# A change to a kernel

A Trainium2 kernel in raw Bass for eight cores. Each change is traced through the code before it is run; then its result is given, and at the end why.

## The inputs

From the reference program:

~~~python
D_MODEL = 1024
BATCH = 4
SEQ = 4096
DEPTH = 1
N_META = 16
CONV_WIDTH = D_MODEL
CONV_KERNEL = 31
POOL_WIDTH = D_MODEL
POOL_WINDOWS = (2, 4, 8, 16)
N_POOL_GROUPS = len(POOL_WINDOWS)
POOL_GROUP_DIM = POOL_WIDTH // N_POOL_GROUPS
N_BRANCHES = 2
D_FF = int(math.ceil(8 * D_MODEL / 3 / 256) * 256)
D_IN = 2 * CONV_WIDTH + POOL_WIDTH + N_BRANCHES * D_MODEL
RMS_EPS = 1e-6
LN_EPS = 1e-5
kernel_name = "hybrid_conv_pool_gated_encoder_block"
def setup_inputs(seed: int = 0) -> dict:
    key = jax.random.key(seed)
    ks = jax.random.split(key, 24)
    f32 = jnp.float32
    L, D = DEPTH, D_MODEL
    def nrm(k, shape, fan_in):
        return jax.random.normal(k, shape, f32) * (fan_in ** -0.5)
    def gain(k, shape):
        return 1.0 + 0.05 * jax.random.normal(k, shape, f32)
    return {
        "x": jax.random.normal(ks[0], (BATCH, SEQ, D), f32),
        "meta_tokens": jax.random.normal(ks[1], (N_META, D), f32),
        "g_mix": gain(ks[2], (L, D)),
        "w_in": nrm(ks[3], (L, D, D_IN), D),
        "b_gate": 0.02 * jax.random.normal(ks[4], (L, N_BRANCHES * D), f32),
        "w_dw": nrm(ks[5], (L, CONV_KERNEL, CONV_WIDTH), CONV_KERNEL),
        "b_dw": 0.02 * jax.random.normal(ks[6], (L, CONV_WIDTH), f32),
        "ln_g": gain(ks[7], (L, CONV_WIDTH)),
        "ln_b": 0.02 * jax.random.normal(ks[8], (L, CONV_WIDTH), f32),
        "w_conv_out": nrm(ks[9], (L, CONV_WIDTH, D), CONV_WIDTH),
        "w_pool": nrm(ks[10], (L, N_POOL_GROUPS, POOL_GROUP_DIM, POOL_GROUP_DIM), POOL_GROUP_DIM),
        "pool_scale": gain(ks[11], (L, POOL_WIDTH)),
        "w_pool_out": nrm(ks[12], (L, POOL_WIDTH, D), POOL_WIDTH),
        "w_o": nrm(ks[13], (L, D, D), D),
        "g_ffn": gain(ks[14], (L, D)),
        "w_ffn_gate": nrm(ks[15], (L, D, D_FF), D),
        "w_ffn_up": nrm(ks[16], (L, D, D_FF), D),
        "w_ffn_down": nrm(ks[17], (L, D_FF, D), D_FF),
        "g_final": gain(ks[18], (D,)),
    }
~~~

## The kernel

This version passes the check below.

~~~python
import numpy as np
import ml_dtypes
import concourse.bass as bass
import concourse.mybir as mybir
from concourse.bass_utils import run_bass_kernel_spmd
F32 = mybir.dt.float32
BF16 = mybir.dt.bfloat16
ALU = mybir.AluOpType
AF = mybir.ActivationFunctionType
D = 1024
KC = 8
SEQ = 4096
BATCH = 4
NMETA = 16
DFF = 2816
NFC = DFF // 128
NCORES = 8
TOK = 2048
TT = 1024
NT = TOK // TT
NB = TT // 512
HALO = 15
EXT = TT + 2 * HALO + 1
REPW = EXT - 3
EXTP = 1056
XROWS = TOK + 2 * HALO + 1
WINS = (2, 4, 8, 16)
RMS_EPS = 1e-6
LN_EPS = 1e-5
GRAN = 64
PSUM_G0 = 10_000_000
RING = 26
UNIT = 1024
PC_BGA, PC_BGB, PC_BDW, PC_LNG, PC_LNB, PC_PSC = 0, 8, 16, 24, 32, 40
PC_COLS = 48
P1_STEPS = ["v0", "v1", "p6", "v2", "c0", "p7", "v3", "c1", "w3", "p4", "v4", "c2", "p5", "v5", "c3", "w2",
            "p2", "v6", "c4", "p3", "v7", "c5", "w1", "p0", "c6", "p1", "c7", "w0"]
P2_STEPS = ["G0", "S", "G1", "P0", "P1", "G2", "P2", "Y0.0", "Y1.0", "Y0.1", "Y1.1"]
for _c in range(3, KC):
    P2_STEPS += [f"G{_c}", f"Y{_c - 1}.0", f"Y{_c - 1}.1", f"P{_c}"]
P2_STEPS += ["Y7.0", "Y7.1"]
def unit_order():
    names = []
    for st in P1_STEPS:
        c = st[1:]
        if st[0] == "v":
            names += [f"val{c}", f"gate{c}"]
        elif st[0] == "p":
            names.append(f"pool{c}")
        elif st[0] == "c":
            names.append(f"cl{c}")
        elif st[0] == "w":
            names.append(f"wp{c}")
    for st in P2_STEPS:
        c = st[1:].split(".")[0]
        if st[0] == "G":
            names += [f"gA{c}", f"gB{c}"]
        elif st[0] == "P":
            names.append(f"po{c}")
        elif st[0] == "Y" and f"co{c}" not in names:
            names.append(f"co{c}")
    names += [f"wo{k}" for k in range(KC)]
    for f in range(NFC):
        names += [f"fg{f}", f"fu{f}"]
    names += [f"fd{h}_{t}" for h in range(2) for t in range(NFC // 2)]
    return names
UNITS = unit_order()
NU = len(UNITS)
class Prod:
    def __init__(self, sem, inc):
        self.sem = sem
        self.inc = inc
        self.count = 0
class Rec(Prod):
    def __init__(self, name, sem, is_pe=False):
        super().__init__(sem, 1)
        self.name = name
        self.is_pe = is_pe
        self.ops = []
        self.waited = {}
class Sched:
    def __init__(self, nc):
        self.nc = nc
        self.bases = {}
        self.lw = {}
        self.rd = {}
        self.gcache = {}
    def gran(self, ap):
        name = ap.tensor.name
        if name not in self.bases:
            return ()
        key = (name, ap.offset, tuple(ap.ap), str(ap.dtype))
        g = self.gcache.get(key)
        if g is not None:
            return g
        base = self.bases[name]
        esz = mybir.dt.size(ap.dtype)
        dims = [(int(s), int(c)) for (s, c) in list(ap.ap)[1:]]
        if not dims:
            dims = [(1, 1)]
        ls, lc = dims[-1]
        outer = dims[:-1]
        span = ((lc - 1) * abs(ls) + 1) * esz if ls != 0 else esz
        offs = [int(ap.offset) * esz]
        for (s, c) in outer:
            if s == 0 or c == 1:
                continue
            offs = [o + i * s * esz for o in offs for i in range(c)]
        gs = set()
        for o in offs:
            lo = (base + o)
            hi = lo + span
            gs.update(range(lo // GRAN, (hi - 1) // GRAN + 1))
        g = frozenset(gs)
        self.gcache[key] = g
        return g
    def _deps(self, rg, wg, prod, val):
        deps = {}
        def upd(p, v):
            if deps.get(p, 0) < v:
                deps[p] = v
        lw, rd = self.lw, self.rd
        for g in rg:
            w = lw.get(g)
            if w is not None:
                upd(*w)
        for g in wg:
            w = lw.get(g)
            if w is not None:
                upd(*w)
            r = rd.get(g)
            if r:
                for p, v in r.items():
                    upd(p, v)
        for g in rg:
            r = rd.get(g)
            if r is None:
                rd[g] = {prod: val}
            else:
                r[prod] = val
        for g in wg:
            lw[g] = (prod, val)
            rd[g] = None
        return deps
    def _waits(self, rec, deps):
        for p, v in deps.items():
            if p is rec:
                if rec.is_pe:
                    continue
                assert v <= rec.count, "self-dependency on unsignaled op"
            if rec.waited.get(p, 0) >= v:
                continue
            rec.waited[p] = v
            rec.ops.append(("wait", p.sem, v))
    def _sets(self, reads, writes, xr, xw):
        rg = set(xr)
        for a in reads:
            rg.update(self.gran(a))
        wg = set(xw)
        for a in writes:
            wg.update(self.gran(a))
        return rg, wg
    def op(self, rec, fn, reads, writes, signal=True, xr=(), xw=()):
        rg, wg = self._sets(reads, writes, xr, xw)
        deps = self._deps(rg, wg, rec, rec.count + 1)
        self._waits(rec, deps)
        rec.ops.append(("ins", fn, signal))
        if signal:
            rec.count += 1
    def dma(self, rec, dsem, out_ap, in_ap, xr=(), xw=(), val=None):
        rg, wg = self._sets([in_ap], [out_ap], xr, xw)
        if val is None:
            val = dsem.count + 16
        deps = self._deps(rg, wg, dsem, val)
        self._waits(rec, deps)
        rec.ops.append(("dma", out_ap, in_ap, dsem.sem))
        dsem.count += 16
    def wait_prod(self, rec, prod):
        if prod.count > 0 and rec.waited.get(prod, 0) < prod.count:
            rec.waited[prod] = prod.count
            rec.ops.append(("wait", prod.sem, prod.count))
def replay(e, rec):
    for o in rec.ops:
        if o[0] == "wait":
            e.wait_ge(o[1], o[2])
        elif o[0] == "ins":
            r = o[1](e)
            if o[2]:
                r.then_inc(rec.sem, 1)
        else:
            e.dma_start(out=o[1], in_=o[2]).then_inc(o[3], 16)
def build_nc():
    nc = bass.Bass("TRN2", target_bir_lowering=False)
    S = Sched(nc)
    xe = nc.dram_tensor("xe", [XROWS, D], F32, kind="ExternalInput")
    wst = nc.dram_tensor("wst", [NU, 128, UNIT], F32, kind="ExternalInput")
    pc_d = nc.dram_tensor("pc", [128, PC_COLS], F32, kind="ExternalInput")
    gb_d = nc.dram_tensor("gb", [128, 3 * D], F32, kind="ExternalInput")
    id_d = nc.dram_tensor("ident", [128, 128], BF16, kind="ExternalInput")
    ic_d = nc.dram_tensor("invc", [128, 32], F32, kind="ExternalInput")
    out_d = nc.dram_tensor("out", [TOK, D], F32, kind="ExternalOutput")
    base0 = (nc.sbuf_base + 63) // 64 * 64
    top = nc.sbuf_top
    def alloc_at(name, shape, dt, off):
        t = nc.alloc_sbuf_tensor_at(name, list(shape), dt, offset=off)
        S.bases[t.name] = off
        return t
    class Area:
        def __init__(self, start, end):
            self.cur = start
            self.end = end
        def get(self, name, shape, dt):
            size = int(np.prod(shape[1:])) * mybir.dt.size(dt)
            off = self.cur
            self.cur += (size + 63) // 64 * 64
            assert self.cur <= self.end, (name, self.cur, self.end)
            return alloc_at(name, shape, dt, off)
    fix = Area(base0, top)
    ring = [fix.get(f"wr{i}", [128, UNIT], BF16) for i in range(RING)]
    uT = fix.get("uT", [128, KC, EXTP], BF16)
    gb = fix.get("gb_s", [128, 3, D], F32)
    pc = fix.get("pc_s", [128, PC_COLS], F32)
    ident = fix.get("ident_s", [128, 128], BF16)
    ones = fix.get("ones_s", [128, 128], F32)
    nhalf = fix.get("nhalf_s", [128, 16], F32)
    lnst = fix.get("lnst", [128, 32], F32)
    invc = fix.get("invc_s", [128, 32], F32)
    NST = 12
    stats = fix.get("stats", [128, NST, 16], F32)
    tmp8 = fix.get("tmp8", [128, 16], F32)
    R0 = fix.cur
    ff = Area(R0, top)
    h1 = [ff.get(f"h1_{s}", [128, D], F32) for s in range(8)]
    vT = ff.get("vT", [128, KC, TT], BF16)
    f_start = ff.cur
    fT = ff.get("fT", [128, NFC, TT], BF16)
    f_end = ff.cur
    sgf = [ff.get(f"sgf{i}", [128, 512], F32) for i in range(2)]
    s_end = ff.cur
    xt = [ff.get(f"xt{i}", [128, D], F32) for i in range(3)]
    ub = [ff.get(f"ub{i}", [128, D], BF16) for i in range(2)]
    sqj = ff.get("sqj", [128, D], BF16)
    m0 = Area(R0, f_start)
    d_sb = m0.get("d_sb", [128, KC, NB, 512], F32)
    m2T = m0.get("m2T", [128, KC, TT], BF16)
    actT = alloc_at("actT", [128, KC, NB, 1024], BF16, R0)
    m1 = Area(f_start, f_end)
    aT = [m1.get(f"aT{i}", [128, EXTP], BF16) for i in range(3)]
    rep = [m1.get(f"rep{i}", [128, 4, EXTP], BF16) for i in range(2)]
    mT = [m1.get(f"mT{i}", [128, 2, TT], BF16) for i in range(2)]
    s1 = m1.get("s1", [128, EXTP], F32)
    s2 = m1.get("s2", [128, EXTP], F32)
    psb = m1.get("psb", [128, EXTP], F32)
    m1b = Area(f_end, s_end)
    sg = [m1b.get(f"sg{i}", [128, 512], F32) for i in range(2)]
    m1c = Area(s_end, s_end + 12288)
    acc_s = m1c.get("acc_s", [128, NB, 512], F32)
    acc_q = m1c.get("acc_q", [128, NB, 512], F32)
    sq = [m1c.get(f"sq{i}", [128, 512], F32) for i in range(2)]
    m2 = Area(f_start, s_end)
    mergedT = m2.get("mergedT", [128, KC, TT], BF16)
    sgA = [m2.get(f"sgA{i}", [128, 512], F32) for i in range(6)]
    sgB = [m2.get(f"sgB{i}", [128, 512], F32) for i in range(6)]
    tn = [m2.get(f"tn{i}", [128, 512], F32) for i in range(4)]
    psum = []
    for i in range(8):
        t = nc.alloc_psum_tensor(f"ps{i}", [128, 512], F32)
        S.bases[t.name] = PSUM_G0 * GRAN + i * 2048
        psum.append(t)
    psum_bf = [p.bitcast(BF16) for p in psum]
    bank = [0]
    def nb():
        b = bank[0]
        bank[0] = (b + 1) % 8
        return b
    def sem(name):
        return nc.alloc_semaphore(name)
    PE = Rec("pe", sem("s_pe"), is_pe=True)
    ACT = Rec("act", sem("s_act"))
    DVE = Rec("dve", sem("s_dve"))
    POOL = Rec("pool", sem("s_pool"))
    SP = Rec("sp", sem("s_sp"))
    gb_sem = [Prod(sem(f"d_gb{i}"), 16) for i in range(3)]
    cst = [Prod(sem(f"d_cst{i}"), 16) for i in range(3)]
    ring_sem = [Prod(sem(f"d_wr{i}"), 16) for i in range(RING)]
    xt_sem = [Prod(sem(f"d_xt{i}"), 16) for i in range(3)]
    xh_sem = [Prod(sem(f"d_xh{i}"), 16) for i in range(8)]
    out_sem = [Prod(sem(f"d_out{i}"), 16) for i in range(8)]
    rep_sem = [Prod(sem(f"d_rep{i}"), 16) for i in range(2)]
    def pcc(col, c):
        return pc[:, col + c:col + c + 1]
    seq = [n for _ in range(NT) for n in range(NU)]
    wstate = {"next": 0, "li": 0, "freed": 0}
    def unit_cols(n):
        return 512 if UNITS[n].startswith("wp") else UNIT
    def load_next():
        li = wstate["next"]
        n = seq[li]
        w = unit_cols(n)
        S.dma(POOL, ring_sem[li % RING], ring[li % RING][:, 0:w], wst.ap()[n][:, 0:w])
        wstate["next"] = li + 1
    def prefetch(limit=None):
        end = min(len(seq), wstate["freed"] + RING)
        if limit is not None:
            end = min(end, wstate["next"] + limit)
        while wstate["next"] < end:
            load_next()
    def take(name):
        li = wstate["li"]
        assert UNITS[seq[li]] == name, (UNITS[seq[li]], name)
        assert li < wstate["next"], name
        wstate["li"] = li + 1
        return ring[li % RING]
    def rel(k=1):
        wstate["freed"] += k
        prefetch()
    stat_i = [0]
    def stat_slot():
        i = stat_i[0]
        stat_i[0] = (i + 1) % NST
        return stats[:, i, :]
    def mm(out, lhsT, rhs, start, stop, signal):
        S.op(PE, lambda e: e.matmul(out, lhsT=lhsT, rhs=rhs, start=start, stop=stop),
             [lhsT, rhs], [out], signal=signal)
    def mm8(bk, w, rhs_of, n, cc=0):
        for k in range(KC):
            mm(psum[bk][:, 0:n], w[:, k * 128:(k + 1) * 128], rhs_of(k), k == 0, k == KC - 1, k == KC - 1)
    def rms_rstd(src, n):
        st = stat_slot()
        ms, rs, me = st[0:n, 0:1], st[0:n, 1:2], st[0:n, 2:3]
        S.op(ACT, lambda e: e.activation(out=sqj[0:n, :], in_=src, func=AF.Square, scale=1.0 / 32.0, accum_out=ms),
             [src], [sqj[0:n, :], ms])
        S.op(DVE, lambda e: e.tensor_scalar(out=me, in0=ms, scalar1=RMS_EPS, scalar2=None, op0=ALU.add), [ms], [me])
        S.op(POOL, lambda e: e.tensor_tensor(out=rs, in0=me, in1=nhalf[0:n, 0:1], op=ALU.pow), [me, nhalf[0:n, 0:1]], [rs])
        return rs
    def norm_chain(src, n, gidx, q):
        norm_scale(src, n, gidx, q, rms_rstd(src, n))
    def norm_scale(src, n, gidx, q, rs):
        u = ub[q][0:n, :]
        g_ap = gb[0:n, gidx, :]
        S.op(DVE, lambda e: e.scalar_tensor_tensor(out=u, in0=src, scalar=rs, in1=g_ap, op0=ALU.mult, op1=ALU.mult),
             [src, rs, g_ap], [u])
    def norm_transpose(n, dstT, col0, q, eng=None):
        b = nb()
        pb = psum_bf[b]
        idn = ident[0:n, 0:n]
        for k in range(KC):
            o = pb[:, k * 128:k * 128 + n]
            i_ = ub[q][0:n, k * 128:(k + 1) * 128]
            S.op(PE, lambda e, o=o, i_=i_: e.transpose(out=o, in_=i_, identity=idn), [i_, idn], [o],
                 signal=(k == KC - 1))
        src3 = pb[:].rearrange("p (k c) -> p k c", k=KC)[:, :, 0:n]
        dst3 = dstT[:, :, col0:col0 + n]
        if eng is DVE:
            S.op(DVE, lambda e: e.tensor_copy(out=dst3, in_=src3), [src3], [dst3])
        else:
            S.op(ACT, lambda e: e.activation(out=dst3, in_=src3, func=AF.Copy), [src3], [dst3])
    SUBS = [(r, min(128, EXT - r)) for r in range(0, EXT, 128)]
    xbuf = {}
    def s0_load(i, idx):
        r, n = SUBS[idx]
        row0 = i * TT + r
        if i == 0 and idx < 8:
            buf, sm = h1[idx], xh_sem[idx]
        else:
            buf, sm = xt[idx % 3], xt_sem[idx % 3]
        xbuf[(i, idx)] = buf
        S.dma(SP, sm, buf[0:n, :], xe.ap()[row0:row0 + n, :])
    def s0_chain(i, idx):
        r, n = SUBS[idx]
        norm_chain(xbuf[(i, idx)][0:n, :], n, 0, idx % 2)
    def s0_transpose(i, idx, eng=None):
        r, n = SUBS[idx]
        norm_transpose(n, uT, r, idx % 2, eng)
    COLS = [(0, 352), (352, 352), (704, 351)]
    vg_w = {}
    def vg_block(c, bi):
        if bi == 0:
            vg_w[c] = (take(f"val{c}"), take(f"gate{c}"))
        wv, wg = vg_w[c]
        c0, n = COLS[bi]
        bv, bg = nb(), nb()
        mm8(bg, wg, lambda k: uT[:, k, c0:c0 + n], n)
        mm8(bv, wv, lambda k: uT[:, k, c0:c0 + n], n)
        sgo = sg[bi % 2][:, 0:n]
        pgi, pvi = psum[bg][:, 0:n], psum[bv][:, 0:n]
        ao = aT[c % 3][:, c0:c0 + n]
        S.op(ACT, lambda e: e.activation(out=sgo, in_=pgi, func=AF.Sigmoid), [pgi], [sgo])
        S.op(DVE, lambda e: e.tensor_tensor(out=ao, in0=pvi, in1=sgo, op=ALU.mult), [pvi, sgo], [ao])
    def im2col(c):
        st = c % 2
        tot = rep_sem[st].count + 16 * 16
        for s_ in range(4):
            for j in range(4):
                o = rep[st][32 * s_:32 * s_ + 32, j, 0:REPW]
                i_ = aT[c % 3][32 * j:32 * j + 32, s_:s_ + REPW]
                S.dma(SP, rep_sem[st], o, i_, val=tot)
    def vg_done(c):
        rel(2)
        if c < 2:
            im2col(c)
    def conv(c):
        st = c % 2
        bia = pcc(PC_BDW, c)
        cl = take(f"cl{c}")
        for b in range(NB):
            bc = nb()
            for q in range(8):
                for j in range(4):
                    o = psum[bc][32 * j:32 * j + 32, :]
                    lt = cl[:, (j * 8 + q) * 32:(j * 8 + q + 1) * 32]
                    r_ = rep[st][:, j, b * 512 + 4 * q:b * 512 + 4 * q + 512]
                    S.op(PE, lambda e, o=o, lt=lt, r_=r_, q=q, j=j: e.matmul(
                        o, lhsT=lt, rhs=r_, start=(q == 0), stop=(q == 7), tile_position=(0, 32 * j)),
                        [lt, r_], [o], signal=(q == 7 and j == 3))
            dso, pci = d_sb[:, c, b, :], psum[bc][:]
            S.op(ACT, lambda e, dso=dso, pci=pci: e.activation(out=dso, in_=pci, func=AF.Identity, bias=bia, scale=1.0),
                 [pci, bia], [dso])
            sqo = acc_q[:, b, :] if c == 0 else sq[b][:]
            S.op(ACT, lambda e, dso=dso, sqo=sqo: e.activation(out=sqo, in_=dso, func=AF.Square), [dso], [sqo])
            if c > 0:
                a_s, a_q = acc_s[:, b, :], acc_q[:, b, :]
                p_s = d_sb[:, 0, b, :] if c == 1 else a_s
                S.op(DVE, lambda e, a_s=a_s, p_s=p_s, dso=dso: e.tensor_tensor(out=a_s, in0=p_s, in1=dso, op=ALU.add),
                     [p_s, dso], [a_s])
                S.op(DVE, lambda e, a_q=a_q, sqo=sqo: e.tensor_tensor(out=a_q, in0=a_q, in1=sqo, op=ALU.add),
                     [a_q, sqo], [a_q])
        rel(1)
        if c + 2 < KC:
            im2col(c + 2)
    def poolcols(i, c):
        wp = take(f"pool{c}")
        for (c0, n) in COLS:
            bp = nb()
            mm8(bp, wp, lambda k: uT[:, k, c0:c0 + n], n)
            po, pi_ = psb[:, c0:c0 + n], psum[bp][:, 0:n]
            S.op(ACT, lambda e, po=po, pi_=pi_: e.activation(out=po, in_=pi_, func=AF.Copy), [pi_], [po])
        rel(1)
        g = c // 2
        w = WINS[g]
        srcb, width = psb, EXT
        step, tgl = 1, 0
        while step < w:
            dstb = (s1, s2)[tgl]
            nw = width - step
            a0, a1, do = srcb[:, 0:nw], srcb[:, step:step + nw], dstb[:, 0:nw]
            S.op(DVE, lambda e, do=do, a0=a0, a1=a1: e.tensor_tensor(out=do, in0=a0, in1=a1, op=ALU.add), [a0, a1], [do])
            srcb, width = dstb, nw
            step *= 2
            tgl ^= 1
        off = HALO - w // 2
        Sw, pm = srcb[:, off:off + TT], psb[:, HALO:HALO + TT]
        mt = mT[g % 2]
        mo = mt[:, c % 2, :]
        S.op(DVE, lambda e: e.scalar_tensor_tensor(out=mo, in0=Sw, scalar=1.0 / w, in1=pm, op0=ALU.mult, op1=ALU.subtract),
             [Sw, pm], [mo])
        if i == NT - 1:
            Sw8 = srcb[:, off + TT - 8:off + TT]
            ic8 = invc[:, g * 8:(g + 1) * 8]
            p8 = psb[:, HALO + TT - 8:HALO + TT]
            t8 = tmp8[:, 0:8]
            mo8 = mt[:, c % 2, TT - 8:TT]
            S.op(DVE, lambda e: e.tensor_tensor(out=t8, in0=Sw8, in1=ic8, op=ALU.mult), [Sw8, ic8], [t8])
            S.op(DVE, lambda e: e.tensor_tensor(out=mo8, in0=t8, in1=p8, op=ALU.subtract), [t8, p8], [mo8])
    def wpool(g):
        wpl = take(f"wp{g}")
        mt = mT[g % 2]
        for b in range(NB):
            for jo in range(2):
                c = 2 * g + jo
                bw = nb()
                for k in range(2):
                    mm(psum[bw][:], wpl[:, k * 256 + jo * 128:k * 256 + jo * 128 + 128], mt[:, k, b * 512:(b + 1) * 512],
                       k == 0, k == 1, k == 1)
                m2o, pwi, sc = m2T[:, c, b * 512:(b + 1) * 512], psum[bw][:], pcc(PC_PSC, c)
                S.op(ACT, lambda e, m2o=m2o, pwi=pwi, sc=sc: e.activation(out=m2o, in_=pwi, func=AF.Identity, scale=sc),
                     [pwi, sc], [m2o])
        rel(1)
    def ln_stats():
        bk = nb()
        psb8 = psum[bk]
        for w, acc in ((0, acc_s), (1, acc_q)):
            for j in range(8):
                o = psb8[:, w * 8 + j:w * 8 + j + 1]
                l_ = acc[:, j // 4, (j % 4) * 128:(j % 4) * 128 + 128]
                mm(o, l_, ones[:, 0:1], True, True, w == 1 and j == 7)
        mean8, msq8, rstd8 = lnst[:, 0:8], lnst[:, 8:16], lnst[:, 16:24]
        ps8, pq8 = psb8[:, 0:8], psb8[:, 8:16]
        S.op(DVE, lambda e: e.tensor_scalar(out=mean8, in0=ps8, scalar1=1.0 / D, scalar2=None, op0=ALU.mult), [ps8], [mean8])
        S.op(DVE, lambda e: e.tensor_tensor(out=msq8, in0=mean8, in1=mean8, op=ALU.mult), [mean8], [msq8])
        S.op(DVE, lambda e: e.scalar_tensor_tensor(out=msq8, in0=pq8, scalar=1.0 / D, in1=msq8, op0=ALU.mult, op1=ALU.subtract), [pq8, msq8], [msq8])
        S.op(DVE, lambda e: e.tensor_scalar(out=msq8, in0=msq8, scalar1=LN_EPS, scalar2=None, op0=ALU.add), [msq8], [msq8])
        S.op(POOL, lambda e: e.tensor_tensor(out=rstd8, in0=msq8, in1=nhalf[:, 0:8], op=ALU.pow), [msq8, nhalf[:]], [rstd8])
        for w, src in ((0, mean8), (1, rstd8)):
            for b in range(NB):
                dg = tn[w * 2 + b][:]
                o3 = dg.rearrange("p (j t) -> p j t", j=4)
                i0 = ident[:].unsqueeze(1).to_broadcast([128, 4, 128])
                s4 = src[:, b * 4:b * 4 + 4]
                i1 = s4.unsqueeze(2).to_broadcast([128, 4, 128])
                S.op(DVE, lambda e, o3=o3, i0=i0, i1=i1: e.tensor_tensor(out=o3, in0=i0, in1=i1, op=ALU.mult),
                     [ident[:], s4], [dg])
                bm = nb()
                mm(psum[bm][:], ones[:], dg, True, True, True)
                dst, pmi = (acc_s, acc_q)[w][:, b, :], psum[bm][:]
                S.op(ACT, lambda e, dst=dst, pmi=pmi: e.activation(out=dst, in_=pmi, func=AF.Copy), [pmi], [dst])
    ti = [0]
    def ln_norm(b):
        mean, rstd = acc_s[:, b, :], acc_q[:, b, :]
        for c in range(KC):
            t = tn[ti[0] % 4][:]
            ti[0] += 1
            dso, ao = d_sb[:, c, b, :], actT[:, c, b, 0:512]
            lg, lb = pcc(PC_LNG, c), pcc(PC_LNB, c)
            S.op(DVE, lambda e, t=t, dso=dso: e.tensor_tensor(out=t, in0=dso, in1=mean, op=ALU.subtract), [dso, mean], [t])
            S.op(DVE, lambda e, t=t: e.tensor_tensor(out=t, in0=t, in1=rstd, op=ALU.mult), [t, rstd], [t])
            S.op(ACT, lambda e, ao=ao, t=t, lg=lg, lb=lb: e.activation(out=ao, in_=t, func=AF.Silu, bias=lb, scale=lg),
                 [t, lg, lb], [ao])
    def gates(c):
        wa, wb = take(f"gA{c}"), take(f"gB{c}")
        for b in range(NB):
            c0 = HALO + b * 512
            for w, dst, col in ((wa, sgA, PC_BGA), (wb, sgB, PC_BGB)):
                bk = nb()
                mm8(bk, w, lambda k: uT[:, k, c0:c0 + 512], 512)
                o, p_, bia = dst[(c % 3) * 2 + b][:], psum[bk][:], pcc(col, c)
                S.op(ACT, lambda e, o=o, p_=p_, bia=bia: e.activation(out=o, in_=p_, func=AF.Sigmoid, bias=bia, scale=1.0),
                     [p_, bia], [o])
        rel(2)
    def pool_out(c):
        w = take(f"po{c}")
        for b in range(NB):
            bk = nb()
            mm8(bk, w, lambda k: m2T[:, k, b * 512:(b + 1) * 512], 512)
            t, p_ = sgB[(c % 3) * 2 + b][:], psum[bk][:]
            S.op(DVE, lambda e, t=t, p_=p_: e.tensor_tensor(out=t, in0=p_, in1=t, op=ALU.mult), [p_, t], [t])
        rel(1)
    co_w = {}
    def conv_out(c, b):
        if b == 0:
            co_w[c] = take(f"co{c}")
        w = co_w[c]
        bk = nb()
        mm8(bk, w, lambda k: actT[:, k, b, 0:512], 512)
        ta, tb, p_ = sgA[(c % 3) * 2 + b][:], sgB[(c % 3) * 2 + b][:], psum[bk][:]
        mo = mergedT[:, c, b * 512:(b + 1) * 512]
        S.op(DVE, lambda e: e.tensor_tensor(out=ta, in0=p_, in1=ta, op=ALU.mult), [p_, ta], [ta])
        S.op(DVE, lambda e: e.tensor_tensor(out=mo, in0=ta, in1=tb, op=ALU.add), [ta, tb], [mo])
    def xres_load(i, s):
        r0 = i * TT + HALO + s * 128
        S.dma(SP, xt_sem[s % 3], xt[s % 3][:], xe.ap()[r0:r0 + 128, :])
    def wo_tile(i, s, wos):
        for h in range(2):
            bo = nb()
            for k in range(KC):
                mm(psum[bo][:], mergedT[:, k, s * 128:(s + 1) * 128], wos[k][:, h * 512:(h + 1) * 512],
                   k == 0, k == KC - 1, k == KC - 1 or (h == 1 and s == 7))
            ho, xi, poi = h1[s][:, h * 512:(h + 1) * 512], xt[s % 3][:, h * 512:(h + 1) * 512], psum[bo][:]
            S.op(DVE, lambda e, ho=ho, xi=xi, poi=poi: e.tensor_tensor(out=ho, in0=poi, in1=xi, op=ALU.add), [poi, xi], [ho])
        if s + 3 < 8:
            xres_load(i, s + 3)
    ff_w = {}
    fi = [0]
    def ffn(f, b):
        if b == 0:
            ff_w[f] = (take(f"fg{f}"), take(f"fu{f}"))
        wg, wu = ff_w[f]
        bg, bu = nb(), nb()
        mm8(bg, wg, lambda k: vT[:, k, b * 512:(b + 1) * 512], 512)
        mm8(bu, wu, lambda k: vT[:, k, b * 512:(b + 1) * 512], 512)
        so, pgi, pui = sgf[fi[0] % 2][:], psum[bg][:], psum[bu][:]
        fi[0] += 1
        fo = fT[:, f, b * 512:(b + 1) * 512]
        S.op(ACT, lambda e: e.activation(out=so, in_=pgi, func=AF.Silu), [pgi], [so])
        S.op(DVE, lambda e: e.tensor_tensor(out=fo, in0=pui, in1=so, op=ALU.mult), [pui, so], [fo])
        if b == NB - 1:
            rel(2)
    def down(i, h):
        wd = []
        for s in range(8):
            bd = nb()
            for jf in range(NFC):
                t, j = jf // 2, jf % 2
                if s == 0 and j == 0:
                    wd.append(take(f"fd{h}_{t}"))
                last_use = s == 7 and j == 1
                mm(psum[bd][:], fT[:, jf, s * 128:(s + 1) * 128], wd[t][:, j * 512:(j + 1) * 512],
                   jf == 0, jf == NFC - 1, jf == NFC - 1 or last_use)
                if last_use and h == 0:
                    rel(1)
            ho, pdi = h1[s][:, h * 512:(h + 1) * 512], psum[bd][:]
            S.op(DVE, lambda e, ho=ho, pdi=pdi: e.tensor_tensor(out=ho, in0=pdi, in1=ho, op=ALU.add), [pdi, ho], [ho])
            if h == 1:
                hs = h1[s][:]
                rs = rms_rstd(hs, 128)
                gf = gb[:, 2, :]
                S.op(DVE, lambda e, hs=hs, rs=rs: e.scalar_tensor_tensor(out=hs, in0=hs, scalar=rs, in1=gf,
                                                                         op0=ALU.mult, op1=ALU.mult), [hs, rs, gf], [hs])
                r0 = i * TT + s * 128
                S.dma(ACT, out_sem[s], out_d.ap()[r0:r0 + 128, :], hs)
        if h == 1:
            rel(NFC // 2)
    def run_p1(i, steps):
        for st in steps:
            k = int(st[1:])
            if st[0] == "v":
                for bi in range(3):
                    vg_block(k, bi)
                vg_done(k)
            elif st[0] == "p":
                poolcols(i, k)
            elif st[0] == "c":
                conv(k)
            else:
                wpool(k)
    s0_load(0, 0)
    S.dma(SP, gb_sem[0], gb[:, 0, :], gb_d.ap()[:, 0:D])
    S.dma(SP, cst[0], ident[:], id_d.ap())
    s0_load(0, 1)
    s0_load(0, 2)
    S.op(POOL, lambda e: e.memset(nhalf[:], -0.5), [], [nhalf[:]])
    S.op(POOL, lambda e: e.memset(ones[:], 1.0), [], [ones[:]])
    warm_i, warm_o = nhalf[:, 0:1], stats[:, 0, 3:4]
    S.op(ACT, lambda e: e.activation(out=warm_o, in_=warm_i, func=AF.Sigmoid), [warm_i], [warm_o])
    prefetch(2)
    s0_chain(0, 0)
    s0_chain(0, 1)
    s0_load(0, 3)
    s0_load(0, 4)
    s0_load(0, 5)
    after = {2: ((0, 0),), 5: ((1, 0), (0, 1)), 8: ((1, 1), (0, 2), (1, 2))}
    for idx in range(9):
        s0_transpose(0, idx, DVE if idx % 2 else ACT)
        if idx + 2 < 9:
            s0_chain(0, idx + 2)
        if idx == 1:
            prefetch(2)
        if idx == 5:
            prefetch(4)
        if idx == 1:
            s0_load(0, 6)
            s0_load(0, 7)
            s0_load(0, 8)
            S.dma(SP, cst[1], pc[:], pc_d.ap())
        for c, bi in after.get(idx, ()):
            vg_block(c, bi)
    prefetch()
    for i in range(NT):
        if i == 0:
            vg_done(0)
            vg_done(1)
        else:
            run_p1(i, P1_STEPS[:2])
        run_p1(i, P1_STEPS[2:])
        if i == 0:
            S.dma(SP, cst[2], invc[:], ic_d.ap())
            S.dma(SP, gb_sem[1], gb[:, 1, :], gb_d.ap()[:, D:2 * D])
            S.dma(SP, gb_sem[2], gb[:, 2, :], gb_d.ap()[:, 2 * D:3 * D])
        for st in P2_STEPS:
            if st == "S":
                ln_stats()
                continue
            c = int(st[1])
            if st[0] == "G":
                gates(c)
                if c == 1:
                    ln_norm(0)
                    ln_norm(1)
                    for s in range(3):
                        xres_load(i, s)
            elif st[0] == "P":
                pool_out(c)
            else:
                conv_out(c, int(st[3]))
                if st[3] == "1":
                    rel(1)
        wos = [take(f"wo{k}") for k in range(KC)]
        prs = None
        for s in range(8):
            wo_tile(i, s, wos)
            if s >= 1:
                norm_scale(h1[s - 1][:], 128, 1, (s - 1) % 2, prs)
            prs = rms_rstd(h1[s][:], 128)
            if s >= 2:
                norm_transpose(128, vT, (s - 2) * 128, s % 2)
        norm_scale(h1[7][:], 128, 1, 1, prs)
        rel(8)
        ffn(0, 0)
        ffn(1, 0)
        norm_transpose(128, vT, 6 * 128, 0)
        ffn(2, 0)
        norm_transpose(128, vT, 7 * 128, 1)
        ffn(0, 1)
        ffn(1, 1)
        ffn(2, 1)
        nxt = i + 1 < NT
        if nxt:
            s0_load(i + 1, 0)
            s0_load(i + 1, 1)
            s0_load(i + 1, 2)
            s0_chain(i + 1, 0)
        for f in range(3, NFC):
            ffn(f, 0)
            ffn(f, 1)
            idx = (f - 3) // 2
            if nxt and f % 2 == 0 and idx < 9:
                if idx + 1 < 9:
                    s0_chain(i + 1, idx + 1)
                s0_transpose(i + 1, idx)
                if idx + 3 < 9:
                    s0_load(i + 1, idx + 3)
        down(i, 0)
        down(i, 1)
    for q in range(8):
        S.wait_prod(ACT, out_sem[q])
    with nc.Block() as block:
        @block.tensor
        def _(e):
            replay(e, PE)
        @block.scalar
        def _(e):
            replay(e, ACT)
        @block.vector
        def _(e):
            replay(e, DVE)
        @block.gpsimd
        def _(e):
            replay(e, POOL)
        @block.sync
        def _(e):
            replay(e, SP)
    return nc
def _weight_units(inputs):
    f32 = np.float32
    def sl(w, c0):
        return np.asarray(w, f32)[0][:, c0:c0 + 128].reshape(KC, 128, 128).transpose(1, 0, 2).reshape(128, UNIT)
    where = {"val": ("w_in", 0), "gate": ("w_in", D), "pool": ("w_in", 2 * D), "gA": ("w_in", 3 * D), "gB": ("w_in", 4 * D),
             "po": ("w_pool_out", 0), "co": ("w_conv_out", 0), "fg": ("w_ffn_gate", 0), "fu": ("w_ffn_up", 0)}
    wst = np.zeros((NU, 128, UNIT), f32)
    wdw = np.asarray(inputs["w_dw"], f32)[0]
    wpad = np.concatenate([wdw, np.zeros((1, D), f32)], 0).reshape(8, 4, KC, 4, 32)
    for n, name in enumerate(UNITS):
        key = name.rstrip("0123456789")
        if name.startswith("fd"):
            h, t = (int(v) for v in name[2:].split("_"))
            rows = np.asarray(inputs["w_ffn_down"], f32)[0][256 * t:256 * t + 256, 512 * h:512 * h + 512]
            wst[n] = rows.reshape(2, 128, 512).transpose(1, 0, 2).reshape(128, UNIT)
            continue
        idx = int(name[len(key):])
        if key == "cl":
            blk = wpad[:, :, idx]
            for s_ in range(4):
                for ch in range(32):
                    wst[n].reshape(128, 4, 8, 32)[32 * s_ + ch, :, :, ch] = blk[:, s_, :, ch].T
        elif key == "wp":
            wst[n, :, 0:512] = np.asarray(inputs["w_pool"], f32)[0][idx].reshape(2, 128, 256).transpose(1, 0, 2).reshape(128, 512)
        elif key == "wo":
            wst[n] = np.asarray(inputs["w_o"], f32)[0][128 * idx:128 * idx + 128]
        else:
            w, c0 = where[key]
            wst[n] = sl(inputs[w], c0 + 128 * idx)
    return wst
def _host_inputs(inputs):
    f32 = np.float32
    x = np.asarray(inputs["x"], f32)
    meta = np.asarray(inputs["meta_tokens"], f32)
    def fm(v):
        return np.ascontiguousarray(np.asarray(v, f32).reshape(KC, 128).T)
    pc = np.zeros((128, PC_COLS), f32)
    bg = np.asarray(inputs["b_gate"], f32)[0]
    pc[:, PC_BGA:PC_BGA + 8] = fm(bg[:D])
    pc[:, PC_BGB:PC_BGB + 8] = fm(bg[D:])
    pc[:, PC_BDW:PC_BDW + 8] = fm(inputs["b_dw"][0])
    pc[:, PC_LNG:PC_LNG + 8] = fm(inputs["ln_g"][0])
    pc[:, PC_LNB:PC_LNB + 8] = fm(inputs["ln_b"][0])
    pc[:, PC_PSC:PC_PSC + 8] = fm(inputs["pool_scale"][0])
    gb = np.stack([np.asarray(inputs["g_mix"], f32)[0], np.asarray(inputs["g_ffn"], f32)[0],
                   np.asarray(inputs["g_final"], f32)], 0).reshape(1, 3 * D)
    gb = np.ascontiguousarray(np.broadcast_to(gb, (128, 3 * D)))
    ident = np.eye(128, dtype=ml_dtypes.bfloat16)
    T = SEQ + NMETA
    shared = {"wst": _weight_units(inputs), "pc": pc, "gb": gb, "ident": ident,}
    maps = []
    for core in range(NCORES):
        b, half = core // 2, core % 2
        xe = np.zeros((XROWS, D), f32)
        if half == 0:
            xe[0:HALO] = meta[NMETA - HALO:NMETA]
            xe[HALO:] = x[b, 0:TOK + HALO + 1]
        else:
            xe[0:HALO + TOK] = x[b, TOK - HALO:SEQ]
        invc = np.zeros((128, 32), f32)
        for g, w in enumerate(WINS):
            left = w // 2
            right = w - 1 - left
            for jj in range(8):
                if half == 0:
                    cnt = w
                else:
                    t = T - 8 + jj
                    cnt = min(t + right + 1, T) - max(t - left, 0)
                invc[:, g * 8 + jj] = 1.0 / cnt
        m = dict(shared)
        m["xe"] = xe
        m["invc"] = invc
        maps.append(m)
    return maps
_NC_CACHE = {}
def kernel(**inputs):
    maps = _host_inputs(inputs)
    if "nc" not in _NC_CACHE:
        _NC_CACHE["nc"] = build_nc()
    nc = _NC_CACHE["nc"]
    res = run_bass_kernel_spmd(nc, maps, core_ids=list(range(NCORES)))
    out = np.empty((BATCH, SEQ, D), np.float32)
    for core in range(NCORES):
        b, half = core // 2, core % 2
        out[b, half * TOK:(half + 1) * TOK] = res.results[core]["out"]
    return out
~~~

## The check

Each version is built for the chip and then run in the instruction-level simulator with its race detector on. The run must end, and the outputs must be finite and agree with the reference within bounds. A version can fail by a data race, a semaphore race, a deadlock, NaN or inf, wrong values, a read of memory that it has not written, or a refusal by the build. The simulator fills memory that was never written with NaN and refuses most reads of bytes that still belong to an earlier tile.

## Change 1, to the kernel above

~~~diff
--- before.py
+++ after.py
@@ -35,10 +35,9 @@
 PC_COLS = 48
 P1_STEPS = ["v0", "v1", "p6", "v2", "c0", "p7", "v3", "c1", "w3", "p4", "v4", "c2", "p5", "v5", "c3", "w2",
             "p2", "v6", "c4", "p3", "v7", "c5", "w1", "p0", "c6", "p1", "c7", "w0"]
-P2_STEPS = ["G0", "S", "G1", "P0", "P1", "G2", "P2", "Y0.0", "Y1.0", "Y0.1", "Y1.1"]
+P2_STEPS = ["G0", "G1", "P0", "P1", "G2", "P2", "Y0.0", "Y1.0", "Y2.0", "Y0.1", "Y1.1", "Y2.1"]
 for _c in range(3, KC):
-    P2_STEPS += [f"G{_c}", f"Y{_c - 1}.0", f"Y{_c - 1}.1", f"P{_c}"]
-P2_STEPS += ["Y7.0", "Y7.1"]
+    P2_STEPS += [f"G{_c}", f"P{_c}", f"Y{_c}.0", f"Y{_c}.1"]
 def unit_order():
     names = []
     for st in P1_STEPS:
@@ -374,6 +373,7 @@
         norm_transpose(n, uT, r, idx % 2, eng)
     COLS = [(0, 352), (352, 352), (704, 351)]
     vg_w = {}
+    i_tile = [0]
     def vg_block(c, bi):
         if bi == 0:
             vg_w[c] = (take(f"val{c}"), take(f"gate{c}"))
@@ -385,8 +385,9 @@
         sgo = sg[bi % 2][:, 0:n]
         pgi, pvi = psum[bg][:, 0:n], psum[bv][:, 0:n]
         ao = aT[c % 3][:, c0:c0 + n]
-        S.op(ACT, lambda e: e.activation(out=sgo, in_=pgi, func=AF.Sigmoid), [pgi], [sgo])
-        S.op(DVE, lambda e: e.tensor_tensor(out=ao, in0=pvi, in1=sgo, op=ALU.mult), [pvi, sgo], [ao])
+        S.op(ACT, lambda e: e.activation(out=sgo, in_=pgi, func=AF.Tanh, scale=0.5), [pgi], [sgo])
+        S.op(DVE, lambda e: e.scalar_tensor_tensor(out=ao, in0=sgo, scalar=1.0, in1=pvi, op0=ALU.add, op1=ALU.mult),
+             [pvi, sgo], [ao])
     def im2col(c):
         st = c % 2
         tot = rep_sem[st].count + 16 * 16
@@ -397,7 +398,7 @@
                 S.dma(SP, rep_sem[st], o, i_, val=tot)
     def vg_done(c):
         rel(2)
-        if c < 2:
+        if c < 2 and (i_tile[0], c) != (0, 0):
             im2col(c)
     def conv(c):
         st = c % 2
@@ -414,7 +415,7 @@
                         o, lhsT=lt, rhs=r_, start=(q == 0), stop=(q == 7), tile_position=(0, 32 * j)),
                         [lt, r_], [o], signal=(q == 7 and j == 3))
             dso, pci = d_sb[:, c, b, :], psum[bc][:]
-            S.op(ACT, lambda e, dso=dso, pci=pci: e.activation(out=dso, in_=pci, func=AF.Identity, bias=bia, scale=1.0),
+            S.op(ACT, lambda e, dso=dso, pci=pci: e.activation(out=dso, in_=pci, func=AF.Identity, bias=bia, scale=0.5),
                  [pci, bia], [dso])
             sqo = acc_q[:, b, :] if c == 0 else sq[b][:]
             S.op(ACT, lambda e, dso=dso, sqo=sqo: e.activation(out=sqo, in_=dso, func=AF.Square), [dso], [sqo])
@@ -476,56 +477,77 @@
                 S.op(ACT, lambda e, m2o=m2o, pwi=pwi, sc=sc: e.activation(out=m2o, in_=pwi, func=AF.Identity, scale=sc),
                      [pwi, sc], [m2o])
         rel(1)
-    def ln_stats():
+    def ln_sums(b):
         bk = nb()
-        psb8 = psum[bk]
         for w, acc in ((0, acc_s), (1, acc_q)):
-            for j in range(8):
-                o = psb8[:, w * 8 + j:w * 8 + j + 1]
-                l_ = acc[:, j // 4, (j % 4) * 128:(j % 4) * 128 + 128]
-                mm(o, l_, ones[:, 0:1], True, True, w == 1 and j == 7)
-        mean8, msq8, rstd8 = lnst[:, 0:8], lnst[:, 8:16], lnst[:, 16:24]
-        ps8, pq8 = psb8[:, 0:8], psb8[:, 8:16]
-        S.op(DVE, lambda e: e.tensor_scalar(out=mean8, in0=ps8, scalar1=1.0 / D, scalar2=None, op0=ALU.mult), [ps8], [mean8])
-        S.op(DVE, lambda e: e.tensor_tensor(out=msq8, in0=mean8, in1=mean8, op=ALU.mult), [mean8], [msq8])
-        S.op(DVE, lambda e: e.scalar_tensor_tensor(out=msq8, in0=pq8, scalar=1.0 / D, in1=msq8, op0=ALU.mult, op1=ALU.subtract), [pq8, msq8], [msq8])
-        S.op(DVE, lambda e: e.tensor_scalar(out=msq8, in0=msq8, scalar1=LN_EPS, scalar2=None, op0=ALU.add), [msq8], [msq8])
-        S.op(POOL, lambda e: e.tensor_tensor(out=rstd8, in0=msq8, in1=nhalf[:, 0:8], op=ALU.pow), [msq8, nhalf[:]], [rstd8])
-        for w, src in ((0, mean8), (1, rstd8)):
-            for b in range(NB):
-                dg = tn[w * 2 + b][:]
-                o3 = dg.rearrange("p (j t) -> p j t", j=4)
-                i0 = ident[:].unsqueeze(1).to_broadcast([128, 4, 128])
-                s4 = src[:, b * 4:b * 4 + 4]
-                i1 = s4.unsqueeze(2).to_broadcast([128, 4, 128])
-                S.op(DVE, lambda e, o3=o3, i0=i0, i1=i1: e.tensor_tensor(out=o3, in0=i0, in1=i1, op=ALU.mult),
-                     [ident[:], s4], [dg])
-                bm = nb()
-                mm(psum[bm][:], ones[:], dg, True, True, True)
-                dst, pmi = (acc_s, acc_q)[w][:, b, :], psum[bm][:]
-                S.op(ACT, lambda e, dst=dst, pmi=pmi: e.activation(out=dst, in_=pmi, func=AF.Copy), [pmi], [dst])
+            for j in range(4):
+                o = psum[bk][:, w * 4 + j:w * 4 + j + 1]
+                mm(o, acc[:, b, j * 128:j * 128 + 128], ones[:, 0:1], True, True, w == 1 and j == 3)
+        mean4, msq4, rstd4 = (lnst[:, b * 16 + 4 * k:b * 16 + 4 * k + 4] for k in range(3))
+        ps4, pq4 = psum[bk][:, 0:4], psum[bk][:, 4:8]
+        S.op(DVE, lambda e: e.tensor_scalar(out=mean4, in0=ps4, scalar1=1.0 / D, scalar2=None, op0=ALU.mult), [ps4], [mean4])
+        S.op(DVE, lambda e: e.tensor_tensor(out=msq4, in0=mean4, in1=mean4, op=ALU.mult), [mean4], [msq4])
+        S.op(DVE, lambda e: e.scalar_tensor_tensor(out=msq4, in0=pq4, scalar=1.0 / D, in1=msq4, op0=ALU.mult, op1=ALU.subtract),
+             [pq4, msq4], [msq4])
+        S.op(DVE, lambda e: e.tensor_scalar(out=msq4, in0=msq4, scalar1=LN_EPS, scalar2=None, op0=ALU.add), [msq4], [msq4])
+        S.op(POOL, lambda e: e.tensor_tensor(out=rstd4, in0=msq4, in1=nhalf[:, 0:4], op=ALU.pow), [msq4, nhalf[:]], [rstd4])
+    def ln_spread(b, w):
+        src = lnst[:, b * 16 + 8 * w:b * 16 + 8 * w + 4]
+        dg = tn[w * 2 + b][:]
+        o3 = dg.rearrange("p (j t) -> p j t", j=4)
+        i0 = ident[:].unsqueeze(1).to_broadcast([128, 4, 128])
+        i1 = src.unsqueeze(2).to_broadcast([128, 4, 128])
+        S.op(DVE, lambda e: e.tensor_tensor(out=o3, in0=i0, in1=i1, op=ALU.mult), [ident[:], src], [dg])
+    def ln_bcast(b, w):
+        bm = nb()
+        dg = tn[w * 2 + b][:]
+        mm(psum[bm][:], ones[:], dg, True, True, True)
+        dst, pmi = (acc_s, acc_q)[w][:, b, :], psum[bm][:]
+        S.op(ACT, lambda e: e.activation(out=dst, in_=pmi, func=AF.Copy), [pmi], [dst])
     ti = [0]
-    def ln_norm(b):
+    lnq = []
+    def ln_chunk(c, b):
         mean, rstd = acc_s[:, b, :], acc_q[:, b, :]
-        for c in range(KC):
-            t = tn[ti[0] % 4][:]
-            ti[0] += 1
-            dso, ao = d_sb[:, c, b, :], actT[:, c, b, 0:512]
-            lg, lb = pcc(PC_LNG, c), pcc(PC_LNB, c)
-            S.op(DVE, lambda e, t=t, dso=dso: e.tensor_tensor(out=t, in0=dso, in1=mean, op=ALU.subtract), [dso, mean], [t])
-            S.op(DVE, lambda e, t=t: e.tensor_tensor(out=t, in0=t, in1=rstd, op=ALU.mult), [t, rstd], [t])
-            S.op(ACT, lambda e, ao=ao, t=t, lg=lg, lb=lb: e.activation(out=ao, in_=t, func=AF.Silu, bias=lb, scale=lg),
-                 [t, lg, lb], [ao])
+        t = tn[ti[0] % 4][:]
+        ti[0] += 1
+        dso, ao = d_sb[:, c, b, :], actT[:, c, b, 0:512]
+        lg, lb = pcc(PC_LNG, c), pcc(PC_LNB, c)
+        S.op(DVE, lambda e: e.tensor_tensor(out=t, in0=dso, in1=mean, op=ALU.subtract), [dso, mean], [t])
+        S.op(DVE, lambda e: e.tensor_tensor(out=t, in0=t, in1=rstd, op=ALU.mult), [t, rstd], [t])
+        S.op(ACT, lambda e: e.activation(out=ao, in_=t, func=AF.Silu, bias=lb, scale=lg), [t, lg, lb], [ao])
+    def ln_step():
+        if lnq:
+            c, b = lnq.pop(0)
+            ln_chunk(c, b)
     def gates(c):
         wa, wb = take(f"gA{c}"), take(f"gB{c}")
+        g = 0
         for b in range(NB):
             c0 = HALO + b * 512
             for w, dst, col in ((wa, sgA, PC_BGA), (wb, sgB, PC_BGB)):
                 bk = nb()
                 mm8(bk, w, lambda k: uT[:, k, c0:c0 + 512], 512)
                 o, p_, bia = dst[(c % 3) * 2 + b][:], psum[bk][:], pcc(col, c)
-                S.op(ACT, lambda e, o=o, p_=p_, bia=bia: e.activation(out=o, in_=p_, func=AF.Sigmoid, bias=bia, scale=1.0),
+                S.op(ACT, lambda e, o=o, p_=p_, bia=bia: e.activation(out=o, in_=p_, func=AF.Tanh, bias=bia, scale=0.5),
                      [p_, bia], [o])
+                if c == 0 and g in (1, 2):
+                    ln_sums(g - 1)
+                if c == 1 and g == 0:
+                    ln_spread(0, 0)
+                    ln_spread(0, 1)
+                    ln_bcast(0, 0)
+                    ln_spread(1, 0)
+                    ln_spread(1, 1)
+                if c == 1 and g == 1:
+                    ln_bcast(0, 1)
+                    lnq.extend((k, 0) for k in range(KC))
+                if c == 1 and g == 2:
+                    ln_bcast(1, 0)
+                if c == 1 and g == 3:
+                    ln_bcast(1, 1)
+                    lnq.extend((k, 1) for k in range(KC))
+                ln_step()
+                g += 1
         rel(2)
     def pool_out(c):
         w = take(f"po{c}")
@@ -533,7 +555,9 @@
             bk = nb()
             mm8(bk, w, lambda k: m2T[:, k, b * 512:(b + 1) * 512], 512)
             t, p_ = sgB[(c % 3) * 2 + b][:], psum[bk][:]
-            S.op(DVE, lambda e, t=t, p_=p_: e.tensor_tensor(out=t, in0=p_, in1=t, op=ALU.mult), [p_, t], [t])
+            S.op(DVE, lambda e, t=t, p_=p_: e.scalar_tensor_tensor(out=t, in0=t, scalar=1.0, in1=p_, op0=ALU.add, op1=ALU.mult),
+                 [p_, t], [t])
+            ln_step()
         rel(1)
     co_w = {}
     def conv_out(c, b):
@@ -544,8 +568,9 @@
         mm8(bk, w, lambda k: actT[:, k, b, 0:512], 512)
         ta, tb, p_ = sgA[(c % 3) * 2 + b][:], sgB[(c % 3) * 2 + b][:], psum[bk][:]
         mo = mergedT[:, c, b * 512:(b + 1) * 512]
-        S.op(DVE, lambda e: e.tensor_tensor(out=ta, in0=p_, in1=ta, op=ALU.mult), [p_, ta], [ta])
+        S.op(DVE, lambda e: e.scalar_tensor_tensor(out=ta, in0=ta, scalar=1.0, in1=p_, op0=ALU.add, op1=ALU.mult), [ta, p_], [ta])
         S.op(DVE, lambda e: e.tensor_tensor(out=mo, in0=ta, in1=tb, op=ALU.add), [ta, tb], [mo])
+        ln_step()
     def xres_load(i, s):
         r0 = i * TT + HALO + s * 128
         S.dma(SP, xt_sem[s % 3], xt[s % 3][:], xe.ap()[r0:r0 + 128, :])
@@ -556,7 +581,8 @@
                 mm(psum[bo][:], mergedT[:, k, s * 128:(s + 1) * 128], wos[k][:, h * 512:(h + 1) * 512],
                    k == 0, k == KC - 1, k == KC - 1 or (h == 1 and s == 7))
             ho, xi, poi = h1[s][:, h * 512:(h + 1) * 512], xt[s % 3][:, h * 512:(h + 1) * 512], psum[bo][:]
-            S.op(DVE, lambda e, ho=ho, xi=xi, poi=poi: e.tensor_tensor(out=ho, in0=poi, in1=xi, op=ALU.add), [poi, xi], [ho])
+            S.op(DVE, lambda e, ho=ho, xi=xi, poi=poi: e.scalar_tensor_tensor(out=ho, in0=poi, scalar=0.5, in1=xi,
+                                                                              op0=ALU.mult, op1=ALU.add), [poi, xi], [ho])
         if s + 3 < 8:
             xres_load(i, s + 3)
     ff_w = {}
@@ -614,21 +640,21 @@
             else:
                 wpool(k)
     s0_load(0, 0)
+    S.dma(SP, cst[0], ident[:], id_d.ap())
     S.dma(SP, gb_sem[0], gb[:, 0, :], gb_d.ap()[:, 0:D])
-    S.dma(SP, cst[0], ident[:], id_d.ap())
     s0_load(0, 1)
     s0_load(0, 2)
     S.op(POOL, lambda e: e.memset(nhalf[:], -0.5), [], [nhalf[:]])
     S.op(POOL, lambda e: e.memset(ones[:], 1.0), [], [ones[:]])
     warm_i, warm_o = nhalf[:, 0:1], stats[:, 0, 3:4]
-    S.op(ACT, lambda e: e.activation(out=warm_o, in_=warm_i, func=AF.Sigmoid), [warm_i], [warm_o])
+    S.op(ACT, lambda e: e.activation(out=warm_o, in_=warm_i, func=AF.Silu), [warm_i], [warm_o])
+    s0_chain(0, 0)
     prefetch(2)
-    s0_chain(0, 0)
     s0_chain(0, 1)
     s0_load(0, 3)
     s0_load(0, 4)
     s0_load(0, 5)
-    after = {2: ((0, 0),), 5: ((1, 0), (0, 1)), 8: ((1, 1), (0, 2), (1, 2))}
+    after = {2: ((0, 0),), 5: ((1, 0), (0, 1)), 8: ((0, 2), (1, 1), (1, 2))}
     for idx in range(9):
         s0_transpose(0, idx, DVE if idx % 2 else ACT)
         if idx + 2 < 9:
@@ -644,8 +670,11 @@
             S.dma(SP, cst[1], pc[:], pc_d.ap())
         for c, bi in after.get(idx, ()):
             vg_block(c, bi)
+            if (c, bi) == (0, 2):
+                im2col(0)
     prefetch()
     for i in range(NT):
+        i_tile[0] = i
         if i == 0:
             vg_done(0)
             vg_done(1)
@@ -656,24 +685,23 @@
             S.dma(SP, cst[2], invc[:], ic_d.ap())
             S.dma(SP, gb_sem[1], gb[:, 1, :], gb_d.ap()[:, D:2 * D])
             S.dma(SP, gb_sem[2], gb[:, 2, :], gb_d.ap()[:, 2 * D:3 * D])
+        if i == 0:
+            hb = pc[:, PC_BGA:PC_BGA + 16]
+            S.op(DVE, lambda e: e.tensor_scalar(out=hb, in0=hb, scalar1=0.5, scalar2=None, op0=ALU.mult), [hb], [hb])
         for st in P2_STEPS:
-            if st == "S":
-                ln_stats()
-                continue
             c = int(st[1])
             if st[0] == "G":
                 gates(c)
-                if c == 1:
-                    ln_norm(0)
-                    ln_norm(1)
-                    for s in range(3):
-                        xres_load(i, s)
             elif st[0] == "P":
                 pool_out(c)
             else:
                 conv_out(c, int(st[3]))
                 if st[3] == "1":
                     rel(1)
+            if st == "P2":
+                for s in range(3):
+                    xres_load(i, s)
+        assert not lnq
         wos = [take(f"wo{k}") for k in range(KC)]
         prs = None
         for s in range(8):
~~~

### Trace

1. Hunks in order.
 - P2_STEPS drops "S", adds Y2 to the first group, and puts P before Y for c>=3.
 - `i_tile` is added. vg_block uses Tanh scale 0.5 and an (in0+1)*in1 product into aT.
 - vg_done skips im2col for (0,0). conv evacuates with scale 0.5.
 - ln_stats becomes ln_sums(b), ln_spread, ln_bcast over lnst, tn, acc_s, acc_q. ln_norm becomes ln_chunk through the queue `lnq`.
 - gates uses Tanh and runs the LN pieces plus ln_step. pool_out and conv_out gain +1 products and ln_step. wo_tile scales by 0.5.
 - Prologue: ident/gb DMA order, Silu warm, s0_chain before prefetch(2), block order at idx 8, im2col(0) early.
 - Main loop: pc columns 0..15 halved at i==0. xres_load moved to after "P2".

2. Is the weight order still consistent? unit_order yields gA0 gB0 gA1 gB1 po0 po1 gA2 gB2 po2 co0 co1 co2, then gA3 gB3 po3 co3. The takes follow: Y0.0, Y1.0, Y2.0 take co0..co2, and later c takes G, P, Y. The releases at Y0.1, Y1.1, Y2.1 come in unit order, each after its unit's last matmul. The ring order holds.

3. Is the algebra right? tanh(g/2)+1 = 2*sigmoid(g). aT carries 2x, and conv evacuates 0.5*psum + b_dw. Gates need bias/2: `hb = pc[:, PC_BGA:PC_BGA + 16]` covers columns 0..15, exactly one 64-byte granule, halved under `i == 0` only, before the first gates; ACT waits on DVE through the tracker, and DVE on cst[1]. ta and tb are each doubled, so mergedT is doubled, and `scalar=0.5` in wo_tile restores it. The factors cancel in both tiles.

4. Are operands legal? In each new scalar_tensor_tensor one input is PSUM (pvi, pq4, p_ or poi) and the other is SBUF. The Trainium skill's PSUM page allows VectorE at most one PSUM tensor input. The POOL pow touches lnst and nhalf, both SBUF. Nothing is refused here.

5. Could early im2col(0) read unwritten aT? It follows (0,2) in `after[8]`, so the three column blocks 0..351, 352..703, 704..1054 are recorded. The SP waits cover the DVE writes. REPW=1052, and the highest read column is 3+1051=1054, which is written. The count goes to 256 once: vg_done(0) skips im2col(0) for tile 0, while tile 1 runs it with i_tile[0]=1. No double load follows.

6. LN statistics. ln_sums(0) and ln_sums(1) run in G0 at g=1 and g=2. For b=0: mean lnst 0..3, msq 4..7, rstd 8..11; for b=1: 16..19, 20..23, 24..27. ln_spread reads b*16+8w: 0, 8, 16, 24, which match. The eight column matmuls in one bank each use start=True into separate columns; clearing bits leaves data intact, as the Trainium skill's PSUM page states, and nothing accumulates there.

7. Do the tn slots collide between pending bcasts and ln_chunk? G1 g=0 fills tn0, tn2, tn1, tn3 and bcast(0,0) reads tn0. At g=1 bcast(0,1) reads tn2, then chunk 0 takes tn0. At g=2 bcast(1,0) reads tn1, then chunk 1 takes tn1. At g=3 bcast(1,1) reads tn3, then chunk 2 takes tn2. Each slot is consumed before reuse. In tile 1 ti starts at 16, and 16%4=0 repeats the pattern.

8. Are closures safe, since replay runs later? ln_chunk, ln_spread and ln_bcast bind their locals per call; gates, pool_out and wo_tile use defaults; hb is assigned only once, at i==0. They hold.

9. When are the 16 chunks drained? G1: g=1,2,3 pop 3. P0: 2, total 5. P1: 2, total 7. G2: 4, total 11. P2: 2, total 13. The queue order is (0..7, b=0), then (0..7, b=1), so (5,1), (6,1), (7,1) remain. They are popped after Y0.0, Y1.0 and Y2.0. actT for b=0 is complete before Y0.0, and b=1 is complete before Y0.1. `assert not lnq` holds.

10. What does the moved xres_load touch? `if st == "P2": for s in range(3): xres_load(i, s)` writes xt[0..2] with 13 chunks done. Addresses: `ff` reaches s_end, then xt0 is at s_end, xt1 at s_end+4096, xt2 at s_end+8192. `m1c = Area(s_end, s_end + 12288)` puts acc_s (2*512*4 = 4096 bytes) at s_end and acc_q at s_end+4096. So xt0 is acc_s and xt1 is acc_q, byte for byte.

11. Do the remaining chunks still need those bytes? ln_chunk reads `mean, rstd = acc_s[:, b, :], acc_q[:, b, :]` for (5,1), (6,1), (7,1). The tracker works in physical granules: the SP DMA waits for the 13 recorded chunks' reads and then writes; chunk (5,1) records a wait on xt_sem[0], and its second op a wait on xt_sem[1]. The order is therefore enforced, and it is the wrong order: mean becomes x rows 15..142 of the tile, columns 512..1023, and rstd becomes the next 128 rows' same columns.

12. Is this a race or a hang? Every access is joined by a full-count wait. The DMA waits only on earlier work, so no cycle forms. The bytes are written ones, finite normal data, and Silu of them is finite.

13. Size of the effect: actT chunks 5, 6 and 7 (384 of 1024 conv channels) for tokens 512..1023 of each tile become silu(g*(d - x)*x' + b), with x' of either sign in place of a positive rstd. These feed every Y*.1, so half of all output tokens carry a conv branch with over a third of its inputs meaningless. That is far beyond rounding. Tile 1 repeats it.

14. Weighing: slots, bias halving, ring order and early im2col close. The overwrite of the broadcast mean and rstd by the residual load, with three chunks outstanding, is certain on every schedule and properly synchronised. The forecast is finite, wrong outputs.

Verdict before the run: it gives wrong values (chance of passing: 3 in 100).

### Result

The version read memory that it had not written, or went out of bounds.

~~~text
RuntimeError: Attempt to read data for sbuf tensor acc_s_112 (id: 75) accessed memory that's potentially conflicting with
  - xt0_91 (line 204, 
~~~

## Trying a fix

Steps 10 and 11 found it: `acc_s_112` is the mean that the last three chunks read, and `xt0_91` is the residual tile loaded over it after "P2". The message is cut after `xt0_91`. The load has to follow the sixteenth `ln_chunk`, popped after "Y2.0".

~~~diff
--- before.py
+++ after.py
@@ -699,5 +699,5 @@
                 if st[3] == "1":
                     rel(1)
-            if st == "P2":
+            if st == "Y2.0":
                 for s in range(3):
                     xres_load(i, s)
~~~

Thirteen chunks are popped through "P2" and three in the first three `conv_out` calls, so the queue is empty when the loads are recorded, and the tracker makes them wait for the last reads of `acc_s` and `acc_q`. The loads still precede `wo_tile`, and counts and space are unchanged. The remaining risk is a second fault in the reordered steps, hidden so far by this read; ring order, scratch reuse and scaling show none. Chance of passing: 93 in 100.

The patched version passed the check.

The pass confirms that loading after "Y2.0" is enough for the refused read and that no second fault follows it in the check; the patched version was not run on a chip. The patch cures the fault, and for `xt[0]` and `xt[1]` it adds no more order than the aliasing needs: it gives up only the loads' place before the first three `conv_out` calls. The load of `xt[2]` moves with them although it lies over `sq`, not over `acc_s` or `acc_q`, and no queued chunk reads those bytes. The other hunks passed together and were not tested one by one.

## Why change 1 failed

The check as printed refuses most reads of bytes that still belong to an earlier tile, and that rule decides this case before any value is compared. Before the change, `ln_norm(0)` and `ln_norm(1)` issued all sixteen chunks in one go, and the residual loads came straight after them, so no read of the mean or rstd was left.

A chip would be harmed by the code's own order: the DVE waits for the DMA, then uses x as mean and rstd. That is not run.

The trace in hindsight. Steps 9 to 11 reached the cause, and their counts stand. Step 12 went wrong in what it drew from "The bytes are written ones, finite normal data". It asked about unwritten memory, races and cycles, and assumed that a written, ordered byte may be read under any tensor name.

Step 13 describes a consequence on a chip, not the first failure here, and step 14 inherits the error by forecasting "finite, wrong outputs". The order noted in step 11 excludes a race but does not make the contents belong to the reader.

To carry over. When a load into an aliased buffer is moved in a kernel that defers work through a queue, count which queued reads of the other name are still to be issued at that point. If any remain, with nothing written again under that other name first, the first of them meets the checker's ownership rule, which refuses most such reads before any value is compared, however well the semaphores order it.
